# A change to a kernel

A Trainium2 kernel in raw Bass for eight cores. Each change is traced through the code before it is run; then its result is given, and at the end why.

## The inputs

From the reference program:

~~~python
D_MODEL = 1024
BATCH = 8
SEQ = 2048
DEPTH = 1
DEC_BATCH = 128
DEC_SEQ = 1
PAST_LEN = 16384
MIX_WIDTH = D_MODEL
MLSTM_WIDTH = MIX_WIDTH // 2
POOL_WIDTH = MIX_WIDTH - MLSTM_WIDTH
N_HEADS = 4
HEAD_DIM = MLSTM_WIDTH // N_HEADS
POOL_WINDOWS = (2, 4, 8, 16)
N_POOL_GROUPS = len(POOL_WINDOWS)
POOL_GROUP_DIM = POOL_WIDTH // N_POOL_GROUPS
POOL_BUF = max(POOL_WINDOWS) - 1
D_FF = 4 * D_MODEL
CHUNK = 64
EPS = 1e-6
IN_COLS = 4 * MLSTM_WIDTH + 2 * N_HEADS + POOL_WIDTH
def setup_inputs(seed: int = 0) -> dict:
    key = jax.random.key(seed)
    ks = jax.random.split(key, 24)
    nrm = jax.random.normal
    f32 = jnp.float32
    d = {}
    d['x_prompt'] = nrm(ks[0], (BATCH, SEQ, D_MODEL), f32)
    d['x_sample'] = nrm(ks[1], (DEC_BATCH, DEC_SEQ, D_MODEL), f32)
    d['c_prompt'] = nrm(ks[2], (BATCH, D_MODEL), f32)
    d['c_sample'] = nrm(ks[3], (DEC_BATCH, D_MODEL), f32)
    d['state_C'] = nrm(ks[4], (DEPTH, DEC_BATCH, N_HEADS, HEAD_DIM, HEAD_DIM), f32) * HEAD_DIM ** -0.5
    d['state_n'] = nrm(ks[5], (DEPTH, DEC_BATCH, N_HEADS, HEAD_DIM), f32) * 0.5
    d['state_m'] = nrm(ks[6], (DEPTH, DEC_BATCH, N_HEADS), f32)
    d['state_pool'] = nrm(ks[7], (DEPTH, DEC_BATCH, POOL_BUF, POOL_WIDTH), f32)
    d['w_ada'] = nrm(ks[8], (DEPTH, D_MODEL, 6 * D_MODEL), f32) * D_MODEL ** -0.5
    d['b_ada'] = nrm(ks[9], (DEPTH, 6 * D_MODEL), f32) * 0.02
    d['g_pre1'] = 1.0 + 0.05 * nrm(ks[10], (DEPTH, D_MODEL), f32)
    d['g_post1'] = 1.0 + 0.05 * nrm(ks[11], (DEPTH, D_MODEL), f32)
    d['w_in'] = nrm(ks[12], (DEPTH, D_MODEL, IN_COLS), f32) * D_MODEL ** -0.5
    d['b_ig'] = 0.1 * nrm(ks[13], (DEPTH, N_HEADS), f32)
    d['b_fg'] = jnp.linspace(3.0, 6.0, N_HEADS, dtype=f32)[None, :] + 0.1 * nrm(ks[14], (DEPTH, N_HEADS), f32)
    d['g_head'] = 1.0 + 0.05 * nrm(ks[15], (DEPTH, HEAD_DIM), f32)
    d['w_pool'] = nrm(ks[16], (DEPTH, N_POOL_GROUPS, POOL_GROUP_DIM, POOL_GROUP_DIM), f32) * POOL_GROUP_DIM ** -0.5
    d['pool_scale'] = 0.5 + 0.1 * nrm(ks[17], (DEPTH, POOL_WIDTH), f32)
    d['w_out'] = nrm(ks[18], (DEPTH, MIX_WIDTH, D_MODEL), f32) * MIX_WIDTH ** -0.5
    d['g_pre2'] = 1.0 + 0.05 * nrm(ks[19], (DEPTH, D_MODEL), f32)
    d['g_post2'] = 1.0 + 0.05 * nrm(ks[20], (DEPTH, D_MODEL), f32)
    d['w_up'] = nrm(ks[21], (DEPTH, D_MODEL, D_FF), f32) * D_MODEL ** -0.5
    d['w_down'] = nrm(ks[22], (DEPTH, D_FF, D_MODEL), f32) * D_FF ** -0.5
    return d
~~~

## The kernel

This version passes the check below. Parts that the changes do not touch are left out, as marked.

~~~python
import contextlib
import numpy as np
import concourse.bass as bass
import concourse.mybir as mybir
from concourse.bass_utils import run_bass_kernel_spmd
F32 = mybir.dt.float32
BF16 = mybir.dt.bfloat16
AF = mybir.ActivationFunctionType
ALU = mybir.AluOpType
AX = mybir.AxisListType
NCORES = 8
D = 1024
SEQ = 2048
NS = 16
NM = NS + 1
# ... lines 16 to 22 left out
MODS = [2, 3, 0, 1, 4, 5, 6, 7, 8, 9, 10, 11]
MODPOS = {t: n for n, t in enumerate(MODS)}
MI = {0: 0, 1: 1, 3: 2, 4: 3}
# ... lines 26 to 34 stand in the diff
    "dve_sample": ("s_ig", "s_fg", "s_g", "s_m", "s_w0", "s_wa0", "s_t", "s_qk", "s_d", "swk", "n0s", "qwT", "abd", "abcs", "tv",
                   "qCs", "tn", "s_ss", "tp", "hTs_p"),
    "act_sample": ("vb", "s_f", "s_wa", "s_e", "s_r", "s_og", "hTs_h", "zs"),
    "act_norm": ("hTa", "sq", "rs"),
    "act_mix": ("W", "wL", "q", "k", "v", "og", "u", "fge", "fgl", "aexp", "mcar", "ns", "Cbf", "hrs", "hh", "pout", "enm"),
    "pe_mix": ("P_ST", "P_KT", "P_NUM", "P_CU", "P_HH", "P_WP", "P_GT", "P_ptr"),
    "pe_z": ("P_XT", "P_G", "P_Q", "P_K", "P_V", "P_O", "P_U", "P_M", "P_MX", "P_silT"),
# ... lines 42 to 56 left out
    def up(self, name, *key, by=1):
        group = GROUP_OF.get(name, name)
        self.now[group] = self.now.get(group, 0) + by
        self.table[(name,) + key] = self.now[group]
        return self.sem(name), by
    def at(self, name, *key):
        if self.final:
            return self.sem(name), self.table[(name,) + key]
        return name, 0
# ... lines 66 to 74 left out
    def wait_ge(self, sem, value):
        if self.seen.get(sem.name, 0) < value:
            self.seen[sem.name] = value
            self.e.wait_ge(sem, value)
def build_nc():
# ... lines 80 to 98 left out
    muscr = nc.dram_tensor("muscr", [2, 4, 512], F32, kind="Internal").ap()
    x1scr = nc.dram_tensor("x1scr", [SEQ, D], F32, kind="Internal").ap()
    x1s_scr = nc.dram_tensor("x1s_scr", [NS, D], F32, kind="Internal").ap()
    gscr = nc.dram_tensor("gscr", [2, NM, D], F32, kind="Internal").ap()
    with contextlib.ExitStack() as st:
        C = Counts(nc, st)
        up, at = C.up, C.at
        sb = lambda name, shape, dt=F32: st.enter_context(nc.sbuf_tensor(name, shape, dt))
# ... lines 107 to 110 left out
        fv = lambda off, n: area32[:, off // 4:off // 4 + n]
# ... lines 112 to 115 left out
        uext = fv(49280, 4 * 272).rearrange("p (g t) -> p g t", g=4)
        sgt = fv(53632, 512)
        wt = [fv(55680 + 1088 * i, 272) for i in range(2)]
# ... lines 119 to 125 stand in the diff
        o = 65536 + 16384
        nsb = fv(o, 1032).rearrange("p (j h c) -> p j h c", j=2, h=4); o += 4128
        mixT = hv(o, 8 * TT).rearrange("p (k t) -> p k t", k=8); o += 4096
        yrow = fv(o, D); o += 4096
        vtok = [hv(o + 2064 * i, 2 * 516).rearrange("p (j h c) -> p j h c", j=2, h=4) for i in range(2)]; o += 4128
        sg = [hv(o + 2048 * i, 2 * 512).rearrange("p (j c) -> p j c", j=2) for i in range(2)]; o += 4096
        mua = fv(o, 4 * 512).rearrange("p (h w t) -> p h w t", h=4, w=2); o += 8192
        Wt = [fv(o + 2048 * j, 512).rearrange("p (h t) -> p h t", h=4) for j in range(2)]
        Wt2 = fv(o, 1024); o += 4096
        kw = [hv(o + 1024 * j, 512).rearrange("p (h t) -> p h t", h=4) for j in range(2)]; o += 2048
        SR = o
        wada = [fv(SR + 16384 * i, 4096).rearrange("p (k n) -> p k n", k=8) for i in range(2)]
        zs = fv(SR, ZCOLS)[0:NS, :]
        xs_row = fv(SR, D)[0:NS, :]
        n0s = fv(SR + 10272, 512)[0:NS, :]
        tAs = fv(SR + 12320, 512); tBs = fv(SR + 14368, 512)
        GAs = fv(SR + 12320, D)[0:NS, :]
        qTs = fv(SR + 16416, 64).rearrange("p (h b) -> p h b", h=4)
        wkTs = fv(SR + 16672, 64).rearrange("p (h b) -> p h b", h=4)
        qwTs = fv(SR + 16416, 128)
        qCs = fv(SR + 16928, 64)
        abcs = fv(SR + 17184, 64).rearrange("p (b h) -> p b h", h=4)
        hist = fv(SR + 17440, 26 * NS)
        vb = hv(SR + 19104, 512)[0:NS, :]
        xs = fv(SR + 20128, D)[0:NS, :]
        C0s = [fv(SR + 24224 + 2048 * i, 512).rearrange("p (h e) -> p h e", h=4) for i in range(4)]
        o = SR + 32768
        XR = [fv(o + 4096 * s, D) for s in range(4)]; o += 16384
        RS = [fv(o + 4096 * s, D) for s in range(4)]; o += 16384
        SPARE = fv(o, D)
# ... lines 156 to 162 stand in the diff
        GA = fv(o, D); o += 4096
        assert o == AREA
        Wup = hv(0, 32768).rearrange("p (b k n) -> p b k n", b=8, k=8)
# ... lines 166 to 172 left out
        modall = sb("modall", [128, 4, 8, NM])
        modT = [modall[:, i, :, :] for i in range(4)]
        Cst = sb("Cst", [128, 4, 129]); Cbf = sb("Cbf", [128, 4, 129], BF16)
        ident = sb("ident", [128, 128]); identb = sb("identb", [128, 128], BF16)
        mbig = sb("mbig", [128, 128])
        wpool_b = sb("wpool_b", [128, 4, 128], BF16); pscol = sb("pscol", [128, 4]); ghcol = sb("ghcol", [128, 1])
        invcnt = sb("invcnt", [128, 4, 16]); wfix = sb("wfix", [128, 16])
        epsc = sb("epsc", [128, 1]); onec = sb("onec", [128, 1])
# ... lines 181 to 186 left out
        baT = sb("baT", [128, 48]); gT = sb("gT", [128, 16])
# ... lines 188 to 203 left out
        def bank(name, *key, evicts=(), fixed=None):
# ... lines 205 to 211 left out
            held[b] = evicts
            if (b in (4, 6)) and fixed is not None:
                held[b + 1] = evicts
            return banks[b], before
        def bank_of(name, *key):
            return banks[place[(name,) + key]]
# ... lines 218 to 222 left out
        def pe(e, w):
            def take(name, *key, evicts, fixed=None):
                bk, before = bank(name, *key, evicts=evicts, fixed=fixed)
                for s in before:
                    w.wait_ge(*at(*s))
                return bk
            def mod(t):
                n = MODPOS[t]
# ... lines 231 to 246 stand in the diff
                    bk = take("P_XT", i, kp, evicts=((("hTa" if kp % 2 else "hTd"), i, kp),))
                    w.wait_ge(*at("xn", i, 1))
                    for kk in range(2):
                        k = 2 * kp + kk
                        for r in range(2):
                            ins = e.transpose(out=bk[:, kk * TT + r * 128:kk * TT + (r + 1) * 128], in_=XR[slot(i, r)][:, k * 128:(k + 1) * 128], identity=ident[:, :])
# ... lines 253 to 255 left out
            def zf(name, i, a, col, evict):
                bk = take(name, i, a, evicts=(evict,))
# ... lines 258 to 263 left out
            def zt(name, i, j, col, evict):
                bk = take(name, i, j, evicts=(evict,))
# ... lines 266 to 306 left out
            def ktr(c):
# ... lines 308 to 310 left out
                w.wait_ge(*at("identb")); w.wait_ge(*at("k", i, 1))
# ... lines 312 to 314 left out
            def num(c):
                i, j = c // 2, c % 2
                take("P_NUM", c, evicts=(("ns", c),), fixed=4)
                w.wait_ge(*at("qa", c)); w.wait_ge(*at("STb", c)); w.wait_ge(*at("v", i, j)); w.wait_ge(*at("vtok1"))
                w.wait_ge(*(at("Cbf0") if c == 0 else at("Cbf", c - 1)))
# ... lines 320 to 564 left out
        def act(e, w):
# ... lines 566 to 583 left out
            def aff(i):
                w.wait_ge(*at("modx", 1, 1)); w.wait_ge(*at("modx", 3, 2))
                for kp in (1, 3):
                    w.wait_ge(*at("P_XT", i, kp))
                    for kk in range(2):
                        k = 2 * kp + kk
                        e.activation(out=hT[:, k, :], in_=two(bank_of("P_XT", i, kp))[:, kk, :], func=AF.Identity,
                                     scale=modT[1][:, k, NS:NM], bias=modT[0][:, k, NS:NM]).then_inc(*up("hTa", i, kp))
# ... lines 592 to 598 left out
            def gates(i):
                w.wait_ge(*at("P_G", i)); w.wait_ge(*at("gb1"))
                if i > 0:
                    w.wait_ge(*at("P_GT", i - 1))
                e.activation(out=Ug[:, :], in_=bank_of("P_G", i)[0:4, TT:2 * TT], func=AF.Exp, scale=-1.0, bias=gb[:, 1:2]).then_inc(*up("fge", i))
                w.wait_ge(*at("fge", i)); w.wait_ge(*at("onec"))
                e.activation(out=Ug[:, :], in_=Ug[:, :], func=AF.Ln, bias=onec[0:4, :]).then_inc(*up("fgl", i))
            def decay(i):
                w.wait_ge(*at("mscan", i)); w.wait_ge(*at("cinit"))
# ... lines 608 to 624 left out
            def vv(i, j):
                w.wait_ge(*at("P_V", i, j))
                if i < 2:
                    w.wait_ge(*at("vtok1"))
                else:
                    w.wait_ge(*at("P_CU", 2 * (i - 2) + 1)); w.wait_ge(*at("P_NUM", 2 * (i - 2) + 1))
                e.activation(out=vtok[i % 2][:, j, :, 0:128], in_=bank_of("P_V", i, j).rearrange("p (h c) -> p h c", h=4), func=AF.Copy).then_inc(*up("v", i, j))
            def oo(i, j):
# ... lines 633 to 636 left out
                e.activation(out=sgt, in_=bank_of("P_O", i, j), func=AF.Exp, scale=-1.0).then_inc(*up("og", i, j, 0))
                w.wait_ge(*at("og", i, j, 0)); w.wait_ge(*at("onec"))
                e.activation(out=sgt, in_=sgt, func=AF.Ln, bias=onec[:, :]).then_inc(*up("og", i, j, 1))
# ... lines 640 to 643 left out
            def uu(i, a):
                w.wait_ge(*at("P_U", i, a))
                w.wait_ge(*(at("halo", i) if i else at("halo0")))
                e.activation(out=uext[:, 2 * a:2 * a + 2, 16:272], in_=two(bank_of("P_U", i, a)), func=AF.Copy).then_inc(*up("u", i, a))
# ... lines 648 to 698 left out
            def aff2(t):
                w.wait_ge(*at("modx", 7, 1)); w.wait_ge(*at("modx", 9, 2))
                if t >= 2:
                    w.wait_ge(*at("P_UP", t - 2, 15))
                for kp in (1, 3):
                    w.wait_ge(*at("P_XT2", t, kp))
                    for kk in range(2):
                        k = 2 * kp + kk
                        e.activation(out=hn2T[t % 2][:, k, :], in_=two(bank_of("P_XT2", t, kp))[:, kk, :], func=AF.Identity,
                                     scale=modT[3][:, k, NS:NM], bias=modT[2][:, k, NS:NM]).then_inc(*up("hTa", "m", t, kp))
            def relu(t, u):
                w.wait_ge(*at("P_UP", t, u))
                n = t * 16 + u
                if n >= 3:
                    pt, pu = (n - 3) // 16, (n - 3) % 16
                    w.wait_ge(*at("sqf_d" if pu % 2 == 0 else "sqf_p", pt, pu))
                if n == 0:
                    w.wait_ge(*at("gst", 11))
                if n == 33:
                    w.wait_ge(*at("sqf_d", "s"))
                e.activation(out=rt[n % 3], in_=bank_of("P_UP", t, u), func=AF.Relu).then_inc(*up("relu", t, u))
            def post(key, kname, Pn, col):
                for half in range(2):
                    w.wait_ge(*at(kname, *key, half))
                    square(smx[0:Pn, col + half:col + half + 1], bank_of(kname, *key, half)[0:Pn, :], Pn, 512, "m" if kname == "P_DN" else "ms", *key, half)
# ... lines 724 to 731 left out
            def s_in():
                w.wait_ge(*at("ldxs"))
                s_norm("x", xs)
                for q in range(6):
                    ncol = 512 if q < 5 else ZCOLS - 2560
                    w.wait_ge(*at("P_zs", q))
                    e.activation(out=zs[:, q * 512:q * 512 + ncol], in_=bank_of("P_zs", q)[0:NS, 0:ncol], func=AF.Copy).then_inc(*up("zs", q))
                e.activation(out=vb, in_=zs[:, CV:CV + 512], func=AF.Copy).then_inc(*up("vb"))
            def s_gates():
# ... lines 741 to 743 left out
                e.activation(out=S(20, 24), in_=S(20, 24), func=AF.Ln, bias=onec[0:NS, :]).then_inc(*up("s_f", 1))
# ... lines 745 to 747 left out
            def s_sig():
# ... lines 749 to 751 left out
                e.activation(out=tBs[0:NS, :], in_=tBs[0:NS, :], func=AF.Ln, bias=onec[0:NS, :]).then_inc(*up("s_og", 1))
# ... lines 753 to 772 left out
            e.activation(out=sil, in_=call, func=AF.Exp, scale=-1.0).then_inc(*up("silexp"))
# ... lines 774 to 846 left out
            for t in range(NTILE):
# ... lines 848 to 850 left out
                if t == 1:
                    w.wait_ge(*at("P_UPs")); w.wait_ge(*at("sqf_p", 1, 15)); w.wait_ge(*at("sqf_d", 1, 14))
                    e.activation(out=rt[0], in_=bank_of("P_UPs"), func=AF.Relu).then_inc(*up("relu", "s"))
# ... lines 854 to 857 left out
                    aff2(t + 1)
                post((t, 1), "P_DN", 128, 56)
                if t == 1:
# ... lines 861 to 885 stand in the diff
                    w.wait_ge(*at("modx", t, 0)); w.wait_ge(*at("gT"))
                    e.tensor_scalar(out=dst, in0=dst, scalar1=1.0, scalar2=None, op0=ALU.add).then_inc(*up("modx", t, 1))
                    w.wait_ge(*at("modx", t, 1))
                    e.tensor_tensor(out=dst, in0=dst, in1=gT[:, g0:g0 + 4].unsqueeze(2).to_broadcast([128, 4, NM]), op=ALU.mult).then_inc(*up("modx", t, 2))
                else:
                    C.table[("modx", t, 1)] = C.table[("modx", t, 0)]
            def pn(i):
                w.wait_ge(*at("rs", "x", i, 1))
# ... lines 894 to 897 left out
            def aff(i):
                w.wait_ge(*at("modx", 1, 1)); w.wait_ge(*at("modx", 3, 2))
                for kp in (0, 2):
                    w.wait_ge(*at("P_XT", i, kp))
                    for kk in range(2):
                        k = 2 * kp + kk
                        e.tensor_scalar(out=hT[:, k, :], in0=two(bank_of("P_XT", i, kp))[:, kk, :], scalar1=modT[1][:, k, NS:NM],
                                        scalar2=modT[0][:, k, NS:NM], op0=ALU.mult, op1=ALU.add).then_inc(*up("hTd", i, kp))
            def gates(i):
                w.wait_ge(*at("fgl", i)); w.wait_ge(*at("onec")); w.wait_ge(*at("cinit"))
# ... lines 908 to 910 left out
                e.tensor_tensor_scan(out=negB[:, :], data0=one, data1=Ug[:, :], initial=carry[:, 1:2], op0=ALU.mult, op1=ALU.add).then_inc(*up("nscan", i))
                w.wait_ge(*at("nscan", i)); w.wait_ge(*at("gb0"))
                e.scalar_tensor_tensor(out=Ug[:, :], in0=bank_of("P_G", i)[0:4, 0:TT], scalar=gb[:, 0:1], in1=negB[:, :], op0=ALU.add, op1=ALU.add).then_inc(*up("Uig", i))
# ... lines 914 to 920 left out
            def cols(i):
# ... lines 922 to 924 left out
                e.tensor_copy(out=ucol[i % 2][:, :, :, :].rearrange("p j w h -> p (j w h)"), in_=bank_of("P_GT", i)[:, 0:16]).then_inc(*up("ucol", i))
# ... lines 926 to 944 left out
            def state(c):
# ... lines 946 to 949 left out
                else:
                    w.wait_ge(*at("Cst0"))
                for h in range(4):
                    e.scalar_tensor_tensor(out=Cst[:, h, :], in0=Cst[:, h, :], scalar=mua[:, h, 1, j * 128 + 127:j * 128 + 128],
                                           in1=cuv[:, h, 0:129], op0=ALU.mult, op1=ALU.add).then_inc(*up("Cst", c, h))
            def heads(i):
# ... lines 956 to 958 left out
                e.tensor_reduce(out=smx[:, 16:24], in_=Wt2.rearrange("p (a c) -> p a c", a=8), axis=AX.X, op=ALU.add).then_inc(*up("hss", i))
# ... lines 960 to 969 left out
                e.scalar_tensor_tensor(out=s8, in0=smx[:, 16:24], scalar=1.0 / 128, in1=s8, op0=ALU.mult, op1=ALU.add).then_inc(*up("hd", i, 3))
# ... lines 971 to 974 left out
            def pooled(i, g):
# ... lines 976 to 982 left out
                if i == 0:
                    w.wait_ge(*at("invcnt"))
                    if g > 0:
                        w.wait_ge(*at("pooled", i, g - 1))
                    e.tensor_tensor(out=wfix[:, :], in0=fin[:, 16:32], in1=invcnt[:, g, :], op=ALU.mult).then_inc(*up("pooled", i, g, "f"))
                    w.wait_ge(*at("pooled", i, g, "f"))
                    e.tensor_tensor(out=pooledT[:, g, 0:16], in0=wfix[:, :], in1=uext[:, g, 16:32], op=ALU.subtract).then_inc(*up("pooled", i, g))
            def yo(i, r):
# ... lines 991 to 994 left out
                e.tensor_tensor(out=smx[:, 44 + r:45 + r], in0=smx[:, c:c + 1], in1=smx[:, c + 1:c + 2], op=ALU.add).then_inc(*up("ss", "y", i, r))
                w.wait_ge(*at("rs", "y", i, r, 1))
# ... lines 997 to 1002 left out
            def pn2(t):
                w.wait_ge(*at("rs", "xm", t, 1))
                for r in range(2):
                    e.tensor_scalar(out=XR[2 + r], in0=XR[2 + r], scalar1=smx[:, 50 + r:51 + r], scalar2=None, op0=ALU.mult).then_inc(*up("xn", "m", t, r))
            def aff2(t):
                w.wait_ge(*at("modx", 7, 1)); w.wait_ge(*at("modx", 9, 2))
                if t >= 2:
                    w.wait_ge(*at("P_UP", t - 2, 15))
                for kp in (0, 2):
                    w.wait_ge(*at("P_XT2", t, kp))
                    for kk in range(2):
                        k = 2 * kp + kk
                        e.tensor_scalar(out=hn2T[t % 2][:, k, :], in0=two(bank_of("P_XT2", t, kp))[:, kk, :], scalar1=modT[3][:, k, NS:NM],
                                        scalar2=modT[2][:, k, NS:NM], op0=ALU.mult, op1=ALU.add).then_inc(*up("hTd", "m", t, kp))
# ... lines 1017 to 1024 left out
            def post(key, kname, Pn, col, n, ga, tag):
                yr = YR[n % 2][0:Pn, :]
                for half in range(2):
# ... lines 1028 to 1032 left out
                    e.tensor_tensor(out=yr[:, half * 512:(half + 1) * 512], in0=bank_of(kname, *key, half)[0:Pn, :], in1=ga[0:Pn, half * 512:(half + 1) * 512],
                                    op=ALU.mult).then_inc(*up("yg", *tag, half))
                w.wait_ge(*at("sq", *tag, 1))
                e.tensor_tensor(out=smx[0:Pn, col + 2:col + 3], in0=smx[0:Pn, col:col + 1], in1=smx[0:Pn, col + 1:col + 2], op=ALU.add).then_inc(*up("ss", *tag))
                w.wait_ge(*at("rs", *tag, 1)); w.wait_ge(*at("yg", *tag, 1)); w.wait_ge(*at(f"ldr{n % 2}", "m", n))
                e.scalar_tensor_tensor(out=yr, in0=yr, scalar=smx[0:Pn, col + 2:col + 3], in1=RES[n % 2][0:Pn, :],
                                       op0=ALU.mult, op1=ALU.add).then_inc(*up("y", n))
            def tail():
                w.wait_ge(*at("P_ptr")); w.wait_ge(*at("modx", 11, 0))
                e.tensor_copy(out=ptmp, in_=bank_of("P_ptr")[0:15, :]).then_inc(*up("ptr"))
                e.tensor_scalar(out=mfin[:, :], in0=negB[:, TT - 1:TT], scalar1=-1.0, scalar2=None, op0=ALU.mult).then_inc(*up("mfin"))
            def s_norm(tag):
                w.wait_ge(*at("sq", "s" + tag, 1))
                e.tensor_tensor(out=S(66, 67), in0=S(64, 65), in1=S(65, 66), op=ALU.add).then_inc(*up("ss", "s" + tag))
            def s_affine(which, ps_name):
                tv = tAs[:, 0:128].rearrange("p (k m) -> p k m", k=8)
                w.wait_ge(*at(ps_name))
                e.tensor_tensor(out=tv, in0=bank_of(ps_name)[:, 0:128].rearrange("p (k m) -> p k m", k=8), in1=modT[2 * which + 1][:, :, 0:NS],
                                op=ALU.mult).then_inc(*(up("hTs_m") if which == 0 else up("hTs_m", 2)))
                w.wait_ge(*(at("hTs_m") if which == 0 else at("hTs_m", 2)))
                e.tensor_tensor(out=hT_s[:, :, :], in0=tv, in1=modT[2 * which][:, :, 0:NS], op=ALU.add).then_inc(*up("hTs", which))
            def s_in():
                s_norm("x")
                w.wait_ge(*at("rs", "sx", 1)); w.wait_ge(*at("gst", 11)); w.wait_ge(*at("P_M", 11))
                e.tensor_scalar(out=xs_row, in0=xs, scalar1=S(66, 67), scalar2=None, op0=ALU.mult).then_inc(*up("xns", 0))
                s_affine(0, "P_XTs")
            def s_small():
                zq, zk = zs[:, CQ:CQ + 512], zs[:, CK:CK + 512]
                gates = zs[:, CIG:CIG + 8]
                t512, tB = tAs[0:NS, :], tBs[0:NS, :]
                w.wait_ge(*at("zs", 5)); w.wait_ge(*at("s1")); w.wait_ge(*at("s2")); w.wait_ge(*at("hTs", 0))
                e.tensor_tensor(out=S(16, 20), in0=gates[:, 0:4], in1=S(56, 60), op=ALU.add).then_inc(*up("s_ig"))
                e.tensor_tensor(out=S(20, 24), in0=gates[:, 4:8], in1=S(60, 64), op=ALU.add).then_inc(*up("s_fg"))
                e.tensor_tensor(out=t512, in0=zq, in1=zk, op=ALU.mult).then_inc(*up("s_t", 0))
                w.wait_ge(*at("s_t", 0))
                e.tensor_reduce(out=S(40, 44), in_=v4(t512), axis=AX.X, op=ALU.add).then_inc(*up("s_t", 1))
# ... lines 1069 to 1078 left out
                e.tensor_reduce(out=S(44, 48), in_=v4(t512), axis=AX.X, op=ALU.add).then_inc(*up("s_d", 0))
# ... lines 1080 to 1084 left out
                w.wait_ge(*at("ident"))
# ... lines 1086 to 1090 left out
                e.tensor_tensor(out=S(44, 48), in0=S(44, 48), in1=S(40, 44), op=ALU.add).then_inc(*up("s_d", 2))
# ... lines 1092 to 1099 left out
                e.tensor_tensor(out=n0s, in0=n0s, in1=tB, op=ALU.add).then_inc(*up("n0s", 1))
            def s_small2():
                w.wait_ge(*at("P_tq"))
                e.tensor_copy(out=qwTs, in_=bank_of("P_tq")[:, 0:128]).then_inc(*up("qwT"))
                e.tensor_copy(out=uTs.rearrange("p g b -> p (g b)"), in_=bank_of("P_tq")[:, 128:192]).then_inc(*up("tp", "u"))
# ... lines 1105 to 1107 left out
                for g in range(4):
                    n = 2 ** (g + 1) - 1
                    e.tensor_reduce(out=tp[:, g, :], in_=hist[:, h0[g]:h0[g] + n * NS].rearrange("p (b r) -> p b r", b=NS), axis=AX.X,
                                    op=ALU.add).then_inc(*up("tp", "r", g))
                w.wait_ge(*at("tp", "r", 3))
                e.tensor_tensor(out=tp, in0=tp, in1=uTs, op=ALU.add).then_inc(*up("tp", "a"))
# ... lines 1114 to 1118 left out
                e.tensor_copy(out=abcs.rearrange("p b h -> p (b h)"), in_=bank_of("P_ab")[:, 0:64]).then_inc(*up("abcs"))
# ... lines 1120 to 1122 left out
            def s_c(b):
                w.wait_ge(*at("P_mv", b))
                e.tensor_copy(out=qCs.rearrange("p (h b) -> p h b", h=4)[:, :, b], in_=bank_of("P_mv", b)[:, 0:4]).then_inc(*up("qCs", b))
# ... lines 1126 to 1132 left out
            def s_num():
# ... lines 1134 to 1136 left out
                e.tensor_tensor(out=v4(tn), in0=v4(bank_of("P_tqc")[0:NS, :]), in1=bc4(S(32, 36)), op=ALU.mult).then_inc(*up("tn", 0))
# ... lines 1138 to 1140 left out
                e.tensor_tensor(out=tn, in0=tn, in1=zv, op=ALU.add).then_inc(*up("tn", 2))
# ... lines 1142 to 1144 left out
                e.tensor_reduce(out=S(48, 52), in_=v4(zv), axis=AX.X, op=ALU.add).then_inc(*up("s_ss", 1))
                w.wait_ge(*at("s_ss", 1))
                e.scalar_tensor_tensor(out=S(48, 52), in0=S(48, 52), scalar=1.0 / 128, in1=S(44, 48), op0=ALU.mult, op1=ALU.add).then_inc(*up("s_ss", 2))
# ... lines 1148 to 1150 left out
            def s_out():
                for half in range(2):
                    w.wait_ge(*at("P_Ys", half)); w.wait_ge(*at("sq", "s", half)); w.wait_ge(*at("ldgas")); w.wait_ge(*at("tn", 9))
                    e.tensor_tensor(out=xs_row[:, half * 512:(half + 1) * 512], in0=bank_of("P_Ys", half)[0:NS, :], in1=GAs[:, half * 512:(half + 1) * 512],
                                    op=ALU.mult).then_inc(*up("yg", "s", half))
                w.wait_ge(*at("sq", "s", 1))
                e.tensor_tensor(out=S(66, 67), in0=S(64, 65), in1=S(65, 66), op=ALU.add).then_inc(*up("ss", "s"))
                w.wait_ge(*at("rs", "s", 1)); w.wait_ge(*at("yg", "s", 1))
                e.scalar_tensor_tensor(out=xs, in0=xs_row, scalar=S(66, 67), in1=xs, op0=ALU.mult, op1=ALU.add).then_inc(*up("x1s"))
                s_norm("x1")
                w.wait_ge(*at("rs", "sx1", 1)); w.wait_ge(*at("x1s"))
# ... lines 1162 to 1167 stand in the diff
            e.tensor_scalar(out=sil, in0=sil, scalar1=1.0, scalar2=None, op0=ALU.add).then_inc(*up("sil1"))
            w.wait_ge(*at("sil1"))
            e.reciprocal(out=sil, in_=sil).then_inc(*up("sil2"))
# ... lines 1171 to 1177 stand in the diff
            pn(1)
            gates(0); cols(0)
            aff(1)
# ... lines 1181 to 1263 left out
        def pool(e, w):
            def weights(c):
                i, j = c // 2, c % 2
                w.wait_ge(*at("mub", i)); w.wait_ge(*at("ucol", i)); w.wait_ge(*at("mbig"))
# ... lines 1268 to 1272 left out
                e.tensor_tensor(out=Wt[j], in0=Wt[j], in1=mbig[:, :].unsqueeze(1).to_broadcast([128, 4, 128]), op=ALU.add).then_inc(*up("D1", c))
# ... lines 1274 to 1279 left out
            def windows(i, groups):
                w.wait_ge(*at("u", i, 1))
                for g in groups:
                    for s in range(g + 1):
                        sh = 2 ** s
                        b = (START[g] + s) % 2
                        if s == 0:
# ... lines 1287 to 1290 left out
                            e.tensor_tensor(out=wt[b][:, sh:272], in0=uext[:, g, sh:272], in1=uext[:, g, 0:272 - sh], op=ALU.add).then_inc(*up("win", i, g, s))
                        else:
# ... lines 1293 to 1295 left out
                            e.tensor_tensor(out=wt[b][:, 2 * sh - 1:272], in0=wt[1 - b][:, 2 * sh - 1:272], in1=wt[1 - b][:, sh - 1:272 - sh],
                                            op=ALU.add).then_inc(*up("win", i, g, s))
# ... lines 1298 to 1306 left out
            def x1(i, r):
                w.wait_ge(*at("yg", i, r, 1)); w.wait_ge(*at(f"ldr{slot(i, r)}", i))
                e.tensor_tensor(out=RS[slot(i, r)], in0=yrow, in1=RS[slot(i, r)], op=ALU.add).then_inc(*up("x1", i, r))
            def s_c(b):
# ... lines 1311 to 1314 left out
                e.tensor_tensor(out=Cb, in0=Cb, in1=v4(tAs), op=ALU.add).then_inc(*up("C1", b))
# ... lines 1316 to 1326 left out
            e.memset(ident[:, :], 1.0).then_inc(*up("ident0"))
            w.wait_ge(*at("ident0"))
            e.affine_select(out=ident[:, :], in_=ident[:, :], pattern=[[-1, 128]], compare_op=ALU.is_equal, fill=0.0, base=0,
                            channel_multiplier=1).then_inc(*up("ident"))
            w.wait_ge(*at("ident"))
            e.dma_start(out=Win[:, :, 0:1024], in_=w_in[:, :, 0:1024]).then_inc(*up("c_win0", by=16))
# ... lines 1333 to 1338 stand in the diff
                            channel_multiplier=-1).then_inc(*up("mbig"))
            e.memset(epsc[:, :], EPS).then_inc(*up("epsc"))
            e.memset(onec[:, :], 1.0).then_inc(*up("onec"))
            e.memset(carry[:, :], 0.0).then_inc(*up("cinit"))
            e.iota(invcnt[:, 0, :], [[1, 16]], base=1, channel_multiplier=0, allow_small_or_imprecise_dtypes=True).then_inc(*up("cnt", 0))
            w.wait_ge(*at("cnt", 0))
            for g in range(1, 4):
                e.tensor_copy(out=invcnt[:, g, :], in_=invcnt[:, 0, :]).then_inc(*up("cnt", g))
            w.wait_ge(*at("cnt", 3))
            for g in range(4):
                e.tensor_scalar(out=invcnt[:, g, :], in0=invcnt[:, g, :], scalar1=float(2 ** (g + 1)), scalar2=None, op0=ALU.min).then_inc(*up("cnt", 4 + g))
            e.memset(vtok[0], 1.0).then_inc(*up("vtok0"))
            e.memset(vtok[1], 1.0).then_inc(*up("vtok1"))
            e.memset(Cst[:, :, :], 0.0).then_inc(*up("Cst0"))
            e.memset(Cbf[:, :, :], 0.0).then_inc(*up("Cbf0"))
            e.memset(uext[:, :, 0:16], 0.0).then_inc(*up("halo0"))
# ... lines 1355 to 1390 left out
        def sp(e, w):
            def ada(n):
                t = MODS[n]
                if n >= 2:
                    w.wait_ge(*at("P_M", MODS[n - 2]))
# ... lines 1396 to 1409 stand in the diff
                for r in range(2):
                    s = slot(i, r)
                    e.dma_start(out=XR[s], in_=x_p[i * TT + r * 128:i * TT + (r + 1) * 128, :]).then_inc(*up(f"ldx{s}", i, by=16))
            def rload(i):
                for r in range(2):
# ... lines 1415 to 1417 left out
                    elif i == 1:
                        w.wait_ge(*at("P_silT"))
# ... lines 1420 to 1427 left out
                    w.wait_ge(*at(f"stx{slot(t, r)}", t))
                    e.dma_start(out=XR[2 + r], in_=x1scr[t * TT + r * 128:t * TT + (r + 1) * 128, :]).then_inc(*up(f"ldxp{r}", t, by=16))
            def cload(b):
                if b >= 7:
                    w.wait_ge(*at(f"stC{b % 7}", b - 7))
                elif b >= 4:
                    w.wait_ge(*at("gst", 11))
                e.dma_start(out=C0s[b % 7], in_=sC[b].rearrange("h d e -> d h e")).then_inc(*up(f"ldC{b % 7}", b, by=16))
            def s_c(b):
                w.wait_ge(*at("C1", b))
                e.dma_start(out=C_s[b].rearrange("h d e -> d h e"), in_=C0s[b % 7]).then_inc(*up(f"stC{b % 7}", b, by=16))
                if b >= 2 and b + 5 < NS:
                    cload(b + 5)
# ... lines 1441 to 1445 left out
            e.dma_start(out=baT[:, :], in_=baT_in[:, :]).then_inc(*up("baT", by=16))
# ... lines 1447 to 1457 left out
            for i in range(NTILE):
# ... lines 1459 to 1466 left out
                if i == 4:
                    w.wait_ge(*at("P_M", 11))
# ... lines 1469 to 1493 left out
                if i in (0, 3):
                    keep(5 if i == 0 else 11)
                if i == 0:
                    gains(10); gains(11)
                    for half in range(2):
                        w.wait_ge(*at("gst", 4 + half))
                        e.dma_start(out=GA[:, half * 512:(half + 1) * 512], in_=gscr[0][NS, half * 512:(half + 1) * 512].partition_broadcast(128)).then_inc(*up(f"ldga{half}", by=16))
                if i == 5:
                    w.wait_ge(*at("zs", 5))
                    e.dma_start(out=pool_s[:, 14, :], in_=zs[:, CU_:CU_ + 512]).then_inc(*up("o_ps1", by=16))
                    w.wait_ge(*at("s_m"))
# ... lines 1505 to 1507 left out
                if i == 6:
                    w.wait_ge(*at("tn", 9)); w.wait_ge(*at("P_th"))
                    e.dma_start(out=GAs, in_=gscr[0][0:NS, :]).then_inc(*up("ldgas", by=16))
                    w.wait_ge(*at("P_U", 7, 1)); w.wait_ge(*at("P_zs", 5))
                    for b in range(5):
                        w.wait_ge(*at(f"c_up{b}"))
                        e.dma_start(out=Wup[:, b, :, :].rearrange("p k n -> p (k n)"), in_=wb_up[b]).then_inc(*up(f"ldup{b}", by=16))
                    w.wait_ge(*at("x1s"))
                    e.dma_start(out=x1s_scr[:, :], in_=xs).then_inc(*up("o_x1s", by=16))
            w.wait_ge(*at("gst", 10)); w.wait_ge(*at("gst", 11)); w.wait_ge(*at("ptr"))
            e.dma_start(out=pool_p[:, :], in_=ptmp).then_inc(*up("o_pool", by=16))
            w.wait_ge(*at("P_ptr")); w.wait_ge(*at("P_NUM", 15)); w.wait_ge(*at("P_WP", 7, 1)); w.wait_ge(*at("pooled", 7, 3))
            for b in range(5, 8):
                w.wait_ge(*at(f"c_up{b}"))
                e.dma_start(out=Wup[:, b, :, :].rearrange("p k n -> p (k n)"), in_=wb_up[b]).then_inc(*up(f"ldup{b}", by=16))
# ... lines 1523 to 1531 left out
            e.dma_start(out=GA, in_=gscr[1][NS, :].partition_broadcast(128)).then_inc(*up("ldga2", by=16))
            w.wait_ge(*at("o_pool"))
            e.dma_start(out=GA2s, in_=gscr[1][0:NS, :]).then_inc(*up("ldga2s", by=16))
# ... lines 1535 to 1635 left out
~~~

## The check

Each version is built for the chip and then run in the instruction-level simulator with its race detector on. The run must end, and the outputs must be finite and agree with the reference within bounds. A version can fail by a data race, a semaphore race, a deadlock, NaN or inf, wrong values, a read of memory that it has not written, or a refusal by the build. The simulator fills memory that was never written with NaN and refuses most reads of bytes that still belong to an earlier tile.

## Change 1, to the kernel above

~~~diff
--- before.py
+++ after.py
@@ -26,9 +26,9 @@
 START, FINAL = [0, 1, 1, 0], [0, 0, 1, 1]
 ITER_MODS = {0: (4, 5), 1: (6, 7), 2: (8, 9), 3: (10, 11)}
 GROUPS = {
-    "pool_const": ("ident0", "ident", "identb", "mbig0", "mbig", "epsc", "onec", "Cst0", "Cbf0", "vtok0", "vtok1", "cnt", "halo0", "cinit"),
+    "pool_const": ("ident0", "ident", "identb", "mbig0", "mbig", "epsc", "onec", "Cst0", "Cbf0", "vtok0", "vtok1", "cnt", "halo0", "cinit", "siluz"),
     "pool_mix": ("qa", "D0", "D1", "hsq", "nsg", "win", "halo", "Ca", "C1", "x1"),
-    "dve_start": ("invcnt", "gb1", "sil1", "sil2", "sil", "siluT"),
+    "dve_start": ("invcnt", "gb1", "sil1", "sil2", "sil", "siluT", "sel"),
     "dve_norm": ("hTd", "xn", "hTs_m", "hTs", "xns", "ss", "yg", "y", "x1s"),
     "dve_mix": ("STb", "wL0", "kw", "Cst", "hss", "hd", "htok", "pooled", "nscan", "Uig", "mscan", "nbm", "ncar", "ucol", "ptr", "mfin"),
     "dve_mod": ("modt", "modx"),
@@ -119,7 +119,8 @@
         pooledT = hv(57856, 4 * TT).rearrange("p (g t) -> p g t", g=4)
         STb = [hv(59904 + 1024 * j, 512).rearrange("p (h t) -> p h t", h=4) for j in range(2)]
         qa = [hv(61952 + 1024 * j, 512).rearrange("p (h t) -> p h t", h=4) for j in range(2)]
-        siluT = fv(64000, 8 * NM).rearrange("p (k m) -> p k m", k=8)
+        siluT = fv(64000, 8 * 32).rearrange("p (k m) -> p k m", k=8)
+        sel = fv(65088, NM)
         abd = fv(64544, 64)[0:NS, :].rearrange("p (b h) -> p b h", h=4)
         uTs = fv(64800, 64).rearrange("p (g b) -> p g b", g=4)
         Wout = hv(65536, 8 * D).rearrange("p (k n) -> p k n", k=8)
@@ -156,7 +157,7 @@
         bb = [fv(o, 512)[0:NM, :], fv(o + 4096, 512)[0:NM, :]]
         gvb = [fv(o + 2048, 512)[0:NM, :], fv(o + 6144, 512)[0:NM, :]]
         o += 4096
-        modt = fv(o + 4096, 512)[0:NM, :]
+        modt = fv(o + 4096, 512)
         rt = [fv(o + 2048 * i, 512) for i in range(3)]
         C0s += [fv(o + 2048 * i, 512).rearrange("p (h e) -> p h e", h=4) for i in range(3)]
         o += 6144
@@ -231,16 +232,18 @@
                 wv = wada[n % 2]
                 bk = take("P_M", t, evicts=(("modt", t),))
                 w.wait_ge(*at("siluT")); w.wait_ge(*at(f"wl{n % 2}", n))
-                for k in range(8):
-                    ins = e.matmul(bk[0:NM, :], lhsT=siluT[:, k, :], rhs=wv[:, k, :], start=(k == 0), stop=(k == 7))
+                for kk in range(2):
+                    for j in range(4):
+                        ins = e.matmul(bk[32 * j:32 * j + 32, :], lhsT=siluT[:, 2 * j + kk, :], rhs=wv[:, 2 * j + kk, :], start=(kk == 0), stop=(kk == 1))
                 ins.then_inc(*up("P_M", t))
             def modx(t):
+                bk = take("P_MX", t, evicts=(("modx", t, 0),))
+                w.wait_ge(*at("modt", t)); w.wait_ge(*at("sel"))
                 if t // 2 in (2, 5):
-                    return
-                bk = take("P_MX", t, evicts=(("modx", t, 0),))
-                w.wait_ge(*at("modt", t))
-                for c in range(4):
-                    ins = e.transpose(out=bk[:, c * NM:(c + 1) * NM], in_=modt[:, c * 128:(c + 1) * 128], identity=ident[0:NM, 0:NM])
+                    ins = e.matmul(bk[0:NM, :], lhsT=sel, rhs=modt, start=True, stop=True)
+                else:
+                    for c in range(4):
+                        ins = e.matmul(bk[:, c * NM:(c + 1) * NM], lhsT=modt[:, c * 128:(c + 1) * 128], rhs=sel, start=True, stop=True)
                 ins.then_inc(*up("P_MX", t))
             def xt(i):
                 for kp in range(4):
@@ -861,25 +864,22 @@
                     post((), "P_DNs", NS, 60)
         def dve(e, w):
             def mod(t):
+                if MODPOS[t] > 0:
+                    w.wait_ge(*at("P_MX", MODS[MODPOS[t] - 1]))
+                w.wait_ge(*at("P_M", t))
+                e.tensor_copy(out=modt, in_=bank_of("P_M", t)).then_inc(*up("modt", t))
+            def modx(t):
                 kind, half = t // 2, t % 2
-                if MODPOS[t] > 0:
-                    pt = MODS[MODPOS[t] - 1]
-                    w.wait_ge(*(at("gst", pt) if pt // 2 in (2, 5) else at("P_MX", pt)))
-                w.wait_ge(*at("P_M", t))
+                w.wait_ge(*at("P_MX", t))
                 if kind in (2, 5):
                     w.wait_ge(*at(f"bb{half}", t)); w.wait_ge(*at(f"gv{half}", t))
-                    e.tensor_tensor(out=modt, in0=bank_of("P_M", t)[0:NM, :], in1=bb[half], op=ALU.add).then_inc(*up("modt", t))
-                    w.wait_ge(*at("modt", t))
-                    e.tensor_tensor(out=modt, in0=modt, in1=gvb[half], op=ALU.mult).then_inc(*up("modx", t, 0))
-                else:
-                    e.tensor_copy(out=modt, in_=bank_of("P_M", t)[0:NM, :]).then_inc(*up("modt", t))
-            def modx(t):
-                kind, half = t // 2, t % 2
-                if kind in (2, 5):
+                    e.tensor_tensor(out=bb[half], in0=bank_of("P_MX", t)[0:NM, :], in1=bb[half], op=ALU.add).then_inc(*up("modx", t, "b"))
+                    w.wait_ge(*at("modx", t, "b"))
+                    e.tensor_tensor(out=bb[half], in0=bb[half], in1=gvb[half], op=ALU.mult).then_inc(*up("modx", t, 0))
                     return
                 dst = modT[MI[kind]][:, half * 4:(half + 1) * 4, :]
                 src = bank_of("P_MX", t)[:, 0:4 * NM].rearrange("p (c m) -> p c m", c=4)
-                w.wait_ge(*at("P_MX", t)); w.wait_ge(*at("baT"))
+                w.wait_ge(*at("baT"))
                 e.tensor_tensor(out=dst, in0=src, in1=baT[:, t * 4:(t + 1) * 4].unsqueeze(2).to_broadcast([128, 4, NM]), op=ALU.add).then_inc(*up("modx", t, 0))
                 if kind in (1, 4):
                     g0 = (0 if kind == 1 else 8) + half * 4
@@ -1162,6 +1162,12 @@
                 e.tensor_scalar(out=xs_row, in0=xs, scalar1=S(66, 67), scalar2=None, op0=ALU.mult).then_inc(*up("xns", 1))
             w.wait_ge(*at("cnt", 7))
             e.reciprocal(out=invcnt[:, :, :], in_=invcnt[:, :, :]).then_inc(*up("invcnt"))
+            w.wait_ge(*at("ident"))
+            e.tensor_tensor(out=sel, in0=ident[:, 0:NM], in1=ident[:, 32:32 + NM], op=ALU.add).then_inc(*up("sel", 0))
+            w.wait_ge(*at("sel", 0))
+            e.tensor_tensor(out=sel, in0=sel, in1=ident[:, 64:64 + NM], op=ALU.add).then_inc(*up("sel", 1))
+            w.wait_ge(*at("sel", 1))
+            e.tensor_tensor(out=sel, in0=sel, in1=ident[:, 96:96 + NM], op=ALU.add).then_inc(*up("sel"))
             w.wait_ge(*at("gbl"))
             e.tensor_scalar(out=gb[:, 1:2], in0=gb[:, 1:2], scalar1=-1.0, scalar2=None, op0=ALU.mult).then_inc(*up("gb1"))
             w.wait_ge(*at("silexp"))
@@ -1171,7 +1177,8 @@
             w.wait_ge(*at("sil2"))
             e.tensor_tensor(out=sil, in0=sil, in1=call, op=ALU.mult).then_inc(*up("sil"))
             w.wait_ge(*at("P_silT"))
-            e.tensor_copy(out=siluT, in_=bank_of("P_silT")[:, 0:8 * NM].rearrange("p (k m) -> p k m", k=8)).then_inc(*up("siluT"))
+            w.wait_ge(*at("siluz"))
+            e.tensor_copy(out=siluT[:, :, 0:NM], in_=bank_of("P_silT")[:, 0:8 * NM].rearrange("p (k m) -> p k m", k=8)).then_inc(*up("siluT"))
             pn(0)
             mod(2); modx(2); mod(3); modx(3); mod(0); modx(0); mod(1); modx(1)
             aff(0)
@@ -1333,6 +1340,7 @@
             e.dma_start(out=Win[:, :, 1024:2048], in_=w_in[:, :, 1024:2048]).then_inc(*up("c_win1", by=16))
             e.dma_start(out=Win[:, :, 2048:ZCOLS], in_=w_in[:, :, 2048:ZCOLS]).then_inc(*up("c_win2", by=16))
             e.tensor_copy(out=identb[:, :], in_=ident[:, :]).then_inc(*up("identb"))
+            e.memset(siluT, 0.0).then_inc(*up("siluz"))
             e.memset(mbig[:, :], 0.0).then_inc(*up("mbig0"))
             w.wait_ge(*at("mbig0"))
             e.affine_select(out=mbig[:, :], in_=mbig[:, :], pattern=[[1, 128]], compare_op=ALU.is_ge, fill=1.0e30, base=0,
@@ -1396,14 +1404,14 @@
                 e.dma_start(out=wada[n % 2].rearrange("p k n -> p (k n)"), in_=w_ada[t]).then_inc(*up(f"wl{n % 2}", n, by=16))
             def gains(t):
                 if t >= 10:
-                    w.wait_ge(*at("modx", t - 6, 0))
+                    w.wait_ge(*at("gst", t - 6))
                 g, half = (0 if t < 6 else 1), t % 2
                 e.dma_start(out=bb[half], in_=b_ada[t * 512:(t + 1) * 512].partition_broadcast(NM)).then_inc(*up(f"bb{half}", t, by=16))
                 e.dma_start(out=gvb[half], in_=g_post[g, half * 512:(half + 1) * 512].partition_broadcast(NM)).then_inc(*up(f"gv{half}", t, by=16))
             def keep(t):
                 g, half = (0 if t < 6 else 1), t % 2
                 w.wait_ge(*at("modx", t, 0))
-                e.dma_start(out=gscr[g][:, half * 512:(half + 1) * 512], in_=modt).then_inc(*up("gst", t, by=16))
+                e.dma_start(out=gscr[g][:, half * 512:(half + 1) * 512], in_=bb[half]).then_inc(*up("gst", t, by=16))
             def xload(i):
                 if i >= 2:
                     w.wait_ge(*at("P_XT", i - 2, 3))
~~~

### Trace

1. Hunks in order.
- GROUPS: "siluz" joins pool_const and "sel" joins dve_start.
- siluT grows to 8 * 32 floats, and sel is new at byte 65088.
- modt takes all 128 partitions.
- PE `mod` writes four 32-partition column tiles. PE `modx` now multiplies by sel and also runs for the gate kinds 2 and 5.
- DVE `mod` becomes one copy, and its `gst` wait goes. DVE `modx` for gates builds the result in bb[half].
- DVE builds sel from ident. The siluT copy waits for siluz and writes 17 of 32 columns.
- Pool memsets siluT.
- SP `gains` waits `gst` t - 6 in place of `modx`. SP `keep` stores bb[half] in place of modt.

2. Group counters. siluz is raised on the pool queue between identb and mbig0, and all of these belong to pool_const. sel is raised three times on DVE, keyed 0, 1 and plain, between invcnt and gb1. One engine raises each group, in program order, so the counts stay well defined.

3. Space. siluT spans 64000 to 65024, where it used to end at 64544. abd is 64544 to 64800 and uTs is 64800 to 65056, so both now lie on siluT. Can DVE write abd while PE still reads siluT? DVE `s_in` has `w.wait_ge(*at("P_M", 11))`, and MODS ends in 11, so every siluT reader is done by then. The calls of s_small and s_small2 are left out, but s_small waits for `hTs` 0, which s_in raises. That dependence closes abd. uTs is copied from P_tq, whose operands come later in the same sample chain.

4. sel spans 65088 to 65156: above uTs (65056) and below Wout (65536). Wup covers bytes 0 to 65536, and its block 7 begins at 57344. That load follows SP waits for `gst` 11 and P_ptr. `gst` 11 follows modx 11, which follows P_MX 11, the last reader of sel.

5. modt at full height. It shares bytes with rt[2] and C0s[6]. relu with n == 0 waits `gst` 11, and cload for b from 4 to 6 waits `gst` 11. Since keep(11) waits modx (11, 0), which follows P_MX 11, the last read of modt is covered.

6. PE `mod` in numbers. For kk=0, j=0..3, `bk[32 * j:32 * j + 32, :]` receives k = 0, 2, 4, 6 with start. For kk=1 the same tiles receive k = 1, 3, 5, 7. Is opening four groups in one bank harmful? The Trainium skill's PSUM page says that clearing on trn2 covers the bank times the 32-partition quadrants written, and groups in different quadrants are independent. Each quadrant has one start, then one accumulate. Output starts 0, 32, 64 and 96 are the legal column tiles.

7. Padding. Columns 17 to 31 of each siluT block are zeroed by `e.memset(siluT, 0.0)`, and the DVE copy waits siluz before writing columns 0 to 16. PE waits siluT, which follows siluz, so the padding rows of modt are zeros and not NaN.

8. sel's values. The sum of ident columns m, 32+m, 64+m and 96+m is one where p mod 32 equals m. `lhsT=modt[:, c * 128:...]`, `rhs=sel` gives [128, 17], the sum of the four partial rows, transposed. For gates, `lhsT=sel, rhs=modt` gives [17, 512]. Both match the full k sum. The four start matmuls at distinct columns accumulate nothing further, so clearing bits does no harm. PE waits "sel" itself, and each DVE add waits for the one before.

9. DVE `mod` reuse of modt. Mod n waits P_MX of mod n-1, the only reader of modt now. That closes the WAR. The P_MX bank is released by modx (t, 0), which comes after the "b" add that reads the bank.

10. The removed wait. Before, mod(5) on DVE waited `at("gst", 4)` because its predecessor 4 is a gate, and mod(11) waited `gst` 10. So the keep(5) DMA, which waits modx (5, 0), could be issued only after the keep(4) DMA had wholly landed. Is that order kept anywhere? Now mod(5) waits only P_MX 4 and P_M 5; modx(5) waits P_MX 5, bb1 and gv1, all independent of keep(4)'s completion. bb[1] is another buffer than bb[0], so nothing there waits either.

11. SP itself. At i = 0 it runs `keep(5 ...)`, then `gains(10); gains(11)`. keep(4) stands in left-out lines. Its increment is on `gst`, and GA's load waits `at("gst", 4 + half)`. All keeps raise the one semaphore `gst` by 16. Values: gst 4 is 16, gst 5 is 32, gst 10 is 48, gst 11 is 64. The only printed wait for `gst` 4 on SP is in gains(10), after keep(5) is issued. So two DMAs are in flight on `gst`, and the wait for 16 follows both.

12. Can that wait be met wrongly? The Trainium skill's DMA page says a DMA's 16 increments come from up to 16 engines that finish independently, that completion is not FIFO per issuing engine, and that two in-flight DMAs on one semaphore let a wait pass early. Thus 10 increments of keep(4) plus 6 of keep(5) satisfy `gst` >= 16. On HWDGE, unused engines' increments are even posted at once: a 17-row store uses few engines, so most of the 16 arrive immediately. The wait can be met by different increments.

13. Consequence. gains(10) then loads b_ada into bb[0] behind a wait that does not prove keep(4) complete. The GA load of half 0 comes after gains(11), whose wait of 32 needs both stores, so that read is sound.

14. The second pair. keep(10) and keep(11) are likewise no longer serialised, but the printed waits that matter are mostly for `gst` 11, the total 64, which needs every store. The trailing `gst` 10 wait comes after cload's wait for 64 or just before another for 64. The defect at `gst` 4 stands alone.

15. tail writes ptmp after modx (11, 0); its address is left out. If it lies on bb, the DVE wait for `gst` 11 in s_in covers the stores, as far as s_in precedes tail.

16. Weighing. Arithmetic, aliasing, padding and PSUM flags hold. The removal of `at("gst", pt)` from DVE leaves stores 4 and 5 sharing `gst` with a wait for 16 between their counts, unless a left-out line on SP waits first. The semaphore race is met at that wait. The forecast is a semaphore race report.

Verdict before the run: it fails with a semaphore race (chance of passing: 12 in 100).

### Result

The version failed with a semaphore race.

~~~text
SemaphoreRace: SP (I-10270) waits for semaphore $161 gst >= 16, which can be met by SP (I-10265) (incremented it to 16) and also by SP (I-10269) (incremented it to 32): on hardware the wait may pass after either.
~~~

## Trying a fix

Steps 10 to 12 name the fault. `gst >= 16` is the `gst` 4 wait in `gains(10)`; I-10265 is likely keep(4) (to 16) and I-10269 keep(5) (to 32). The repair must land each pair's first store before its second is issued; `keep` covers 10 and 11 too, whereas a DVE wait would tie modt to SP again.

~~~diff
--- before.py
+++ after.py
@@ -1412,4 +1412,6 @@
                 g, half = (0 if t < 6 else 1), t % 2
                 w.wait_ge(*at("modx", t, 0))
+                if half:
+                    w.wait_ge(*at("gst", t - 1))
                 e.dma_start(out=gscr[g][:, half * 512:(half + 1) * 512], in_=bb[half]).then_inc(*up("gst", t, by=16))
             def xload(i):
~~~

Store 5 now starts only after count 16, and store 11 only after 48. Store 10 depends on the gain load behind the wait for 32, so one store at a time is in flight. No count changes, and each new wait concerns a store already issued, so no cycle is expected. The risks left are faults the first report may hide: a left-out tile over bb[0], which the stores now read, or the extra PSUM bank taken for gates. Chance of passing: 80 in 100.

The patched version passed the check.

The run confirms that the patch cures the fault; it was not run on a chip. Stores 4 and 5, and 10 and 11, no longer overlap. "must land" is too strong: a separate semaphore per half would do too. "Store 10 depends on the gain load behind the wait for 32" is false: `gains(10)` issues that load before `gains(11)` waits. SP's program order puts store 10 after both. The wait before store 11 was not tested alone.

## Why change 1 failed

Before the change, DVE `mod` held mod(5) on `w.wait_ge(*(at("gst", pt) if pt // 2 in (2, 5) else at("P_MX", pt)))` until store 4 had landed, and `keep(5)` waits for modx (5, 0). That alone kept the stores apart.

The deciding rule comes from the message and the Trainium skill's DMA page: DMAs in flight that share a semaphore can fill each other's count. On a chip the wait may pass while store 4 still reads bb[0] (not run).

The trace in hindsight. The forecast was right, by the real cause. Steps 10 to 12 decided it.

Step 11 is false in "The only printed wait for `gst` 4 on SP is in gains(10)": the GA loop's `at("gst", 4 + half)` with half 0 is a second one, though `seen`, already 32, drops it.

keep(4)'s place on SP rested on left-out lines; the message confirms that its increment to 16 comes before store 5's. Step 14 on the trailing wait rests on the left-out calls of cload: its other ground, "just before another for 64", would not clear a wait for 48 that either store can meet, just as the wait for 32 in gains(11) did not clear the reported one. The patched version does not test this, since its wait before store 11 already covers 48. Step 15 rests on the unseen address of ptmp; the pass shows no race there in the patched version, but not which of its grounds holds.

To carry over. When a change removes a cross-engine wait on a DMA's completion, list the DMAs that share that semaphore. For each wait that asks for a count below the total, check that every DMA that it does not count is still issued after that wait, or after the DMAs that it counts have landed.
